# Unit plan for the last hidden-column group of the down projection: which k-tile pairs take the seven-product scheme, and the order of units in its two blocks

A Trainium2 kernel in Tile, reviewed for correctness before it was run.

## The reference

~~~python
import math
import jax, jax.numpy as jnp
from jax import lax
import numpy as np
D_MODEL = 2048
BATCH = 1
SEQ = 256
DEPTH = 1
CHUNK = 64
Q_BLOCK = 128
ATT_HEADS = 4
ATT_HEAD_DIM = 128
ATT_V_DIM = 2 * ATT_HEAD_DIM
ATT_WIDTH = ATT_HEADS * ATT_V_DIM
ROPE_THETA = 10000.0
CONV_CH = D_MODEL - ATT_WIDTH
CONV_WIDTH = 31
QK_COLS = ATT_HEADS * 2 * ATT_HEAD_DIM
IN_COLS = 2 * QK_COLS + ATT_WIDTH + 2 * CONV_CH
MIX_WIDTH = ATT_WIDTH + CONV_CH
FFN_HIDDEN = int(math.ceil(8 * D_MODEL / 3 / 256) * 256)
EPS = 1e-6
LN_EPS = 1e-5
kernel_name = "hybrid_diffattn_conformerconv_block"
def rms_norm(x, g, eps=EPS):
    xf = x.astype(jnp.float32)
    y = xf * lax.rsqrt(jnp.mean(xf * xf, axis=-1, keepdims=True) + eps)
    return (y * g.astype(jnp.float32)).astype(x.dtype)
def layer_norm(x, g, b, eps=LN_EPS):
    xf = x.astype(jnp.float32)
    mu = jnp.mean(xf, axis=-1, keepdims=True)
    var = jnp.mean(jnp.square(xf - mu), axis=-1, keepdims=True)
    y = (xf - mu) * lax.rsqrt(var + eps)
    return (y * g.astype(jnp.float32) + b.astype(jnp.float32)).astype(x.dtype)
def rope_tables(seq, dim):
    inv_freq = ROPE_THETA ** (-jnp.arange(0, dim, 2, dtype=jnp.float32) / dim)
    ang = jnp.arange(seq, dtype=jnp.float32)[:, None] * inv_freq[None, :]
    ang = jnp.concatenate([ang, ang], axis=-1)
    return jnp.cos(ang), jnp.sin(ang)
def apply_rope(t, cos, sin):
    half = t.shape[-1] // 2
    t1, t2 = t[..., :half], t[..., half:]
    rot = jnp.concatenate([-t2, t1], axis=-1)
    c = cos[None, :, None, None, :].astype(t.dtype)
    s = sin[None, :, None, None, :].astype(t.dtype)
    return t * c + rot * s
def diff_attention(q, k, v, lam):
    B, S, H, _, d = q.shape
    E = v.shape[-1]
    nb = S // Q_BLOCK
    scale = 1.0 / math.sqrt(d)
    qb = q.reshape(B, nb, Q_BLOCK, H, 2, d).transpose(1, 0, 2, 3, 4, 5)
    key_chunk = jnp.arange(S) // CHUNK
    def one_block(args):
        q_blk, i = args
        q_chunk = (i * Q_BLOCK + jnp.arange(Q_BLOCK)) // CHUNK
        s = jnp.einsum('bqhcd,bkhcd->bhcqk', q_blk, k).astype(jnp.float32) * scale
        mask = key_chunk[None, :] <= q_chunk[:, None]
        s = jnp.where(mask[None, None, None], s, -jnp.inf)
        p = jax.nn.softmax(s, axis=-1)
        w = p[:, :, 0] - lam * p[:, :, 1]
        return jnp.einsum('bhqk,bkhe->bqhe', w.astype(v.dtype), v)
    out = lax.map(one_block, (qb, jnp.arange(nb)))
    return out.transpose(1, 0, 2, 3, 4).reshape(B, S, H, E)
def causal_depthwise_conv(u, w, b):
    y = lax.conv_general_dilated(
        u, w.astype(u.dtype), window_strides=(1,), padding=[(CONV_WIDTH - 1, 0)],
        dimension_numbers=('NWC', 'WIO', 'NWC'), feature_group_count=u.shape[-1])
    return y + b.astype(u.dtype)
def setup_inputs(seed: int = 0) -> dict:
    key = jax.random.key(seed)
    ks = jax.random.split(key, 20)
    f32 = jnp.float32
    L = DEPTH
    d = ATT_HEAD_DIM
    nrm = lambda k, shape, s: jax.random.normal(k, shape, f32) * s
    return {
        "x": jax.random.normal(ks[0], (BATCH, SEQ, D_MODEL), f32),
        "norm1_g": 1.0 + nrm(ks[1], (L, D_MODEL), 0.02),
        "w_in": nrm(ks[2], (L, D_MODEL, IN_COLS), D_MODEL ** -0.5),
        "q_norm_g": 1.0 + nrm(ks[3], (L, d), 0.02),
        "k_norm_g": 1.0 + nrm(ks[4], (L, d), 0.02),
        "lambda_q1": nrm(ks[5], (L, d), 0.1),
        "lambda_k1": nrm(ks[6], (L, d), 0.1),
        "lambda_q2": nrm(ks[7], (L, d), 0.1),
        "lambda_k2": nrm(ks[8], (L, d), 0.1),
        "subln_g": 1.0 + nrm(ks[9], (L, ATT_V_DIM), 0.02),
        "conv_w": nrm(ks[10], (L, CONV_WIDTH, 1, CONV_CH), CONV_WIDTH ** -0.5),
        "conv_b": nrm(ks[11], (L, CONV_CH), 0.02),
        "conv_ln_g": 1.0 + nrm(ks[12], (L, CONV_CH), 0.02),
        "conv_ln_b": nrm(ks[13], (L, CONV_CH), 0.02),
        "w_out": nrm(ks[14], (L, MIX_WIDTH, D_MODEL), MIX_WIDTH ** -0.5),
        "norm2_g": 1.0 + nrm(ks[15], (L, D_MODEL), 0.02),
        "w_gate": nrm(ks[16], (L, D_MODEL, FFN_HIDDEN), D_MODEL ** -0.5),
        "w_up": nrm(ks[17], (L, D_MODEL, FFN_HIDDEN), D_MODEL ** -0.5),
        "w_down": nrm(ks[18], (L, FFN_HIDDEN, D_MODEL), FFN_HIDDEN ** -0.5),
    }
def reference(x, norm1_g, w_in, q_norm_g, k_norm_g, lambda_q1, lambda_k1,
              lambda_q2, lambda_k2, subln_g, conv_w, conv_b, conv_ln_g,
              conv_ln_b, w_out, norm2_g, w_gate, w_up, w_down):
    B, S, D = x.shape
    H, d = ATT_HEADS, ATT_HEAD_DIM
    cos, sin = rope_tables(S, d)
    h = x
    for l in range(DEPTH):
        lambda_init = 0.8 - 0.6 * math.exp(-0.3 * l)
        xn = rms_norm(h, norm1_g[l])
        proj = jnp.einsum('bsd,dn->bsn', xn, w_in[l].astype(xn.dtype))
        q, k, v, ga, gg = jnp.split(
            proj, np.cumsum([QK_COLS, QK_COLS, ATT_WIDTH, CONV_CH]).tolist(), axis=-1)
        q = q.reshape(B, S, H, 2, d)
        k = k.reshape(B, S, H, 2, d)
        v = v.reshape(B, S, H, ATT_V_DIM)
        q = apply_rope(rms_norm(q, q_norm_g[l]), cos, sin)
        k = apply_rope(rms_norm(k, k_norm_g[l]), cos, sin)
        lam = (jnp.exp(jnp.sum(lambda_q1[l].astype(jnp.float32) * lambda_k1[l].astype(jnp.float32)))
               - jnp.exp(jnp.sum(lambda_q2[l].astype(jnp.float32) * lambda_k2[l].astype(jnp.float32)))
               + lambda_init)
        att = diff_attention(q, k, v, lam)
        att = rms_norm(att, subln_g[l]) * (1.0 - lambda_init)
        att = att.reshape(B, S, ATT_WIDTH)
        u = ga * jax.nn.sigmoid(gg)
        u = causal_depthwise_conv(u, conv_w[l], conv_b[l])
        u = jax.nn.silu(layer_norm(u, conv_ln_g[l], conv_ln_b[l]))
        mixed = jnp.concatenate([att, u], axis=-1)
        h = h + jnp.einsum('bsm,md->bsd', mixed, w_out[l].astype(mixed.dtype))
        hn = rms_norm(h, norm2_g[l])
        a = jnp.einsum('bsd,df->bsf', hn, w_gate[l].astype(hn.dtype))
        bu = jnp.einsum('bsd,df->bsf', hn, w_up[l].astype(hn.dtype))
        h = h + jnp.einsum('bsf,fd->bsd', jax.nn.silu(a) * bu, w_down[l].astype(hn.dtype))
    return h
_drawn_inputs = setup_inputs
def setup_inputs(seed=0):
    import zlib
    import numpy as np
    out = dict(_drawn_inputs(seed))
    spreads = {}
    factors = {'norm1_g': 2.857,
     'q_norm_g': 5.88,
     'k_norm_g': 5.66,
     'lambda_k2': 3.823,
     'subln_g': 5.333,
     'conv_b': 3.369,
     'conv_ln_g': 6.362,
     'conv_ln_b': 7.004,
     'norm2_g': 4.373}
    for name, (base, spread) in spreads.items():
        noise = np.random.default_rng([zlib.crc32(name.encode()), seed]).standard_normal(out[name].shape)
        drawn = base * np.exp(spread * noise) if base else spread * noise
        out[name] = __import__('jax').numpy.asarray(drawn.astype(out[name].dtype))
    for name, factor in factors.items():
        out[name] = (out[name] * factor).astype(out[name].dtype)
    return out
~~~

## The kernel before

This version passed the check below.

Parts that the change does not touch are left out, as marked.

~~~python
import bisect
import math
from collections import deque
from contextlib import ExitStack
import numpy as np
import concourse.bass as bass
import concourse.tile as tile
from concourse import mybir
from concourse.masks import make_identity
from concourse._compat import with_exitstack
F32 = mybir.dt.float32
F32R = mybir.dt.float32r
AF = mybir.ActivationFunctionType
ALU = mybir.AluOpType
AX = mybir.AxisListType
P = 128
D = 2048
S = 256
NM = S // P
CHUNK = 64
H = 4
DH = 128
E = 2 * DH
CC = 1024
NCT = CC // P
W = 31
FF = 5632
KD = D // P
N = 512
LINE = 128
EPS = 1e-6
LN_EPS = 1e-5
LAMBDA_INIT = 0.8 - 0.6 * math.exp(0.0)
THETA = 10000.0
MASKED = -3.0e38
ROWS = (("norm1_g", "g1", KD), ("norm2_g", "g2", KD), ("subln_g", "sg", 2),
        ("conv_b", "cb", NCT), ("conv_ln_g", "lg", NCT), ("conv_ln_b", "lb", NCT))
VECS = ("q_norm_g", "k_norm_g", "lambda_q1", "lambda_k1", "lambda_q2", "lambda_k2")
NR = sum(n for _, _, n in ROWS)
AT = {key: sum(n for _, _, n in ROWS[:i]) for i, (_, key, _) in enumerate(ROWS)}
NK = 2
WARM = 17
XPARTS = (range(0, 1), range(1, 2)) + tuple(range(k, k + 2) for k in range(2, 16, 2))
CONV_BLOCKS = (2, 2, 2, 2)
H_FROM = 5
AHEAD = 2
ROUND_AHEAD, MINUS_AHEAD = 3, 5
RAW_BUFS = 4
AUX = 4
MINUS_FROM = 8
LAG = (3, 2, 6)
HL_BUFS = 4
KTILE_US = 1.30
TAP_US = 0.396
CHAIN_US = 0.127
LO_US = 0.568
FGROUPS = (4, 4, 3)
HK = KD // 2
NS = 4
REST = [k for k in range(KD) if k % HK >= NS]
TWOS = [tuple(REST[i : i + 2]) for i in range(0, len(REST), 2)]
ORDER = "sgGsgGsUUsUu"
FIRST = "gugusGsUsGsU"
Q1, Q6, Q7, Q5, Q2, Q4, Q3, QX = range(8)
PRODUCTS = ((Q6, 5, 1), (Q7, 6, 2), (Q5, 4, 3), (Q1, 0, 5), (Q2, 1, 6), (Q4, 2, 0), (Q3, 3, 4))
DOWN = (dict(pairs=((1, 0), (1, 1), (2, 0)), order=("sgGsgGgsuUuUu",) * 2),
        dict(pairs=((4, 0), (4, 1), (5, 0)), order=("sgGsgGgsuUuUu",) * 2),
        dict(pairs=((8, 0), (8, 1), (9, 0)), order=("sGsGgsUUu", "sGsGGsUUu")))
RAW_AHEAD = 5
LOAD_AHEAD, DMA_AHEAD, SUMS_AHEAD, HI_AHEAD, LO_AHEAD = 9, 5, 5, 4, 3
BLOCKS = 2 * KD + 1
TO_TRANSPOSE = 5
def rope_constants():
    inv = np.float32(THETA) ** (-np.arange(0, DH, 2, dtype=np.float32) / np.float32(DH))
    ang = np.arange(S, dtype=np.float32)[:, None] * inv[None, :].astype(np.float32)
    c, s = np.cos(ang), np.sin(ang)
    return np.ascontiguousarray(
        np.stack([np.concatenate([c, c], -1), np.concatenate([-s, s], -1)], 1).astype(np.float32)
    )
@with_exitstack
def tile_block(
    ctx: ExitStack,
    tc: tile.TileContext,
    x, xt, conv_w, vecs, rope, wts, out, placed_at,
):
    nc = tc.nc
    PSUM = bass.MemoryType.PSUM
    act, dve, pool, pe, sp = nc.scalar, nc.vector, nc.gpsimd, nc.tensor, nc.sync
    const = ctx.enter_context(tc.tile_pool(name="const", bufs=1))
    wp = ctx.enter_context(tc.tile_pool(name="wp", bufs=4))
    early = ctx.enter_context(tc.tile_pool(name="early", bufs=2))
    prestack = ExitStack()
    pre = prestack.enter_context(tc.tile_pool(name="pre", bufs=2))
    once = prestack.enter_context(tc.tile_pool(name="once", bufs=1))
    small = prestack.enter_context(tc.tile_pool(name="small", bufs=4))
    acc_ps = ctx.enter_context(tc.tile_pool(name="acc", bufs=4, space=PSUM))
    aux_ps = ctx.enter_context(tc.tile_pool(name="aux", bufs=AUX, space=PSUM))
    h = [pre.tile([P, D], F32, tag=f"h{m}", name=f"h{m}", bufs=1) for m in range(NM)]
    rstd2 = [const.tile([P, 1], F32, tag=f"rstd2_{m}", name=f"rstd2_{m}") for m in range(NM)]
    ident = const.tile([P, P], F32, tag="ident", name="ident")
    make_identity(nc, ident)
    arena = [const.tile([P, BLOCKS, P], F32R, tag=f"l{x}", name=f"l{x}") for x in ("hi", "lo")]
    neghalf = once.tile([P, 8], F32, tag="neghalf", name="neghalf")
    pool.memset(neghalf, -0.5)
    def warm_up(n):
        warm = aux_ps.tile([P, N], F32, tag="aux", name="ps_warm")
        for _ in range(n):
            pe.transpose(warm[:, :P], ident, ident)
    warm_up(WARM)
    cols = once.tile([P, NR], F32, tag="cols", name="cols")
    halves_of_x = [early.tile([P, HK, S], F32, tag="wb", name="xt") for _ in range(2)]
    def x_load(ks, queue):
        i, k = divmod(ks[0], HK)
        n = len(ks)
        queue.dma_start(out=halves_of_x[i][:, k : k + n].rearrange("p k s -> p (k s)"),
                        in_=xt[:, NR + ks[0] * S : NR + (ks[0] + n) * S])
    head = pre.tile([P, NK * N], F32, tag="lod", name="head", bufs=1)[:, : NR + S]
    act.dma_start(out=head, in_=xt[:, : NR + S])
    x_load(XPARTS[1], act)
    pool.tensor_scalar(cols, head[:, :NR], 1.0, 0.0, ALU.mult, ALU.add)
    act.copy(small.tile([P, 8], F32, tag="rsq", name="first"), neghalf)
    def col(key, k):
        return cols[:, AT[key] + k : AT[key] + k + 1]
    cw = pre.tile([P, LINE * 2], F32, tag="cw", name="cw", bufs=1)[:, : NCT * W].rearrange("p (c w) -> p c w", c=NCT)
    gcs = {}
    neg_lam = once.tile([P, 1], F32, tag="neg_lam", name="neg_lam")
    rt = pre.tile([P, NM, 2, DH], F32, tag="vb", name="rt")
    gb = pre.tile([P, 2, DH], F32, tag="att", name="gb", bufs=4)
    lamv = pre.tile([P, 4, DH], F32, tag="vc", name="lamv")
    def late_loads():
        sp.dma_start(out=cw.rearrange("p c w -> p (c w)"), in_=conv_w)
        for t, v in ((gb, vecs[:2]), (lamv, vecs[2:])):
            sp.dma_start(out=t, in_=v.rearrange("(o v) d -> o v d", o=1).to_broadcast(list(t.shape)))
        sp.dma_start(out=rt, in_=rope.rearrange("(m p) c d -> p m c d", p=P))
    def late_constants():
        late_loads()
        while not normed:
            yield
        yield from lag(16)
        act.mul(cols[:, AT["sg"] : AT["sg"] + 2], cols[:, AT["sg"] : AT["sg"] + 2], 1.0 - LAMBDA_INIT)
        act.mul(gb[:, 0, :], gb[:, 0, :], 1.0 / math.sqrt(DH))
        hd = DH // 2
        for i, key in enumerate("qk"):
            for m in range(NM):
                t = pre.tile([P, 2, DH], F32, tag=f"gcs{key}{m}", name=f"gcs{key}{m}", bufs=1)
                pool.tensor_tensor(t[:, 0, :], rt[:, m, 0, :], gb[:, i, :], ALU.mult)
                pool.tensor_tensor(t[:, 1, :hd], rt[:, m, 1, :hd], gb[:, i, hd:], ALU.mult)
                pool.tensor_tensor(t[:, 1, hd:], rt[:, m, 1, hd:], gb[:, i, :hd], ALU.mult)
                gcs[key, m] = t
        lp = pre.tile([P, 2, DH], F32, tag="att", name="lp", bufs=4)
        for i in range(2):
            pool.tensor_tensor(lp[:, i, :], lamv[:, 2 * i, :], lamv[:, 2 * i + 1, :], ALU.mult)
        yield from lag(4)
        dve.tensor_reduce(ls, lp, AX.X, ALU.add)
    ls = once.tile([P, 2], F32, tag="ls", name="ls")
    def negative_lambda():
        le = once.tile([P, 2], F32, tag="le", name="le")
        act.activation(le, ls, AF.Exp)
        pool.tensor_tensor(neg_lam, le[:, 1:2], le[:, 0:1], ALU.subtract)
        pool.tensor_scalar(neg_lam, neg_lam, 1.0, -LAMBDA_INIT, ALU.mult, ALU.add)
    def rsqrt_mean(dst, ss, n, eps):
        k = dst.shape[-1]
        t = small.tile([P, 8], F32, tag="rsq", name="rsq")
        pool.tensor_scalar(t[:, :k], ss, 1.0 / n, eps, ALU.mult, ALU.add)
        pool.tensor_tensor(dst, t[:, :k], neghalf[:, :k], ALU.pow)
    slot = [0]
    halves = {}
    def lhs_pair(pfx, k):
        if k % 2 == 0:
            halves[pfx] = lhs_two(pfx, k)
        return tuple(t[:, k % 2, :] for t in halves[pfx])
    def lhs_two(pfx, k):
        at = slot[0] % (KD // 2) * 4
        slot[0] += 1
        return arena_two(at)
    def arena_two(at):
        return tuple(a[:, at : at + 4].rearrange("p (k m) c -> p k (m c)", k=2) for a in arena)
    def split_scaled(pair, src, scale):
        hi, lo = pair
        act.activation(hi, src, AF.Copy, scale=scale)
        dve.scalar_tensor_tensor(lo, src, scale, hi.bitcast(F32), ALU.mult, ALU.subtract)
    running = []
    def start(gen):
        running.append(gen)
    def resume():
        for g in list(running):
            if next(g, StopIteration) is StopIteration:
                running.remove(g)
    def lag(n):
        for _ in range(n):
            yield
    held = [0]
    def room(n, hold=0):
        while held[0] + n > AUX:
            yield
        held[0] += hold
    side = []
    credit = [0.0]
    turn = [0]
    def spend(us):
        credit[0] -= us
    def run_side():
        credit[0] = min(credit[0] + KTILE_US, KTILE_US)
        while side and credit[0] > 0:
            side_step()
    def side_step():
        two = side[:2]
        turn[0] += 1
        q = two[turn[0] % len(two)]
        spend(TAP_US if len(two) > 1 else TAP_US + CHAIN_US)
        q.popleft()()
        if not q:
            side.remove(q)
    chunks = []
    before = {}
    def block(w, cols, ks, xs, done=None, bkey=None, first=True, last=True, spare=False, cuts=()):
        ks = list(ks)
        cols = [(cols, N)] if isinstance(cols, int) else cols
        width = sum(n for _, n in cols)
        bkey = bkey if bkey is not None else ("b", len(chunks))
        i = 0
        cuts = list(cuts)
        while i < len(ks):
            part = ks[i : i + (cuts.pop(0) if cuts else NK * N // width)]
            i += len(part)
            chunks.append(dict(w=w, k0=part[0], nk=len(part), cols=cols, width=width, xs=xs, bkey=bkey,
                               first=part[0] == ks[0] and first, last=last and i == len(ks),
                               done=done if i == len(ks) else None, spare=spare, by_dma=False,
                               load=load_chunk, round=round_chunk,
                               split=split_chunk, multiply=multiply))
    next_weight = [0]
    def weights(parts):
        n = sum(w for _, _, _, w in parts)
        src = wts[next_weight[0] : next_weight[0] + P * n].rearrange("(p n) -> p n", n=n)
        placed_at.append((next_weight[0], n, parts))
        next_weight[0] += P * n
        return src
    def load_chunk(c):
        view = lambda t: t.rearrange("p (k n) -> p k n", n=c["width"])[:, : c["nk"]]
        c["view"] = view
        if c.get("spare_raw"):
            c["raw"] = view(early.tile([P, 4 * N], F32, tag="wb", name="raw")[:, : NK * N])
        else:
            c["raw"] = view(wp.tile([P, NK * N], F32, tag="raw", name="raw", bufs=RAW_BUFS))
        ks = c["ks"] if "ks" in c else range(c["k0"], c["k0"] + c["nk"])
        c["src"] = src = weights([(c["w"], k, col, n) for k in ks for col, n in c["cols"]])
        sp.dma_start(out=c["raw"].rearrange("p k n -> p (k n)"), in_=src)
    def minus_chunk(c):
        c["lo"] = c["view"](pre.tile([P, NK * N], F32R, tag="lod", name="lod", bufs=1))
        act.activation(c["lo"], c["raw"], AF.Copy, scale=-1.0)
        pool.dma_start(out=c["lo"].rearrange("p k n -> p (k n)"), in_=c["src"].bitcast(F32R), accum_op=ALU.add)
    def round_chunk(c):
        c["hi"] = c["view"](wp.tile([P, NK * N], F32R, tag="whi", name="whi", bufs=HL_BUFS))
        act.copy(c["hi"], c["raw"])
        if c["by_dma"]:
            c["lo"] = c["view"](wp.tile([P, NK * N], F32R, tag="wlo", name="wlo", bufs=HL_BUFS))
            act.activation(c["lo"], c["raw"], AF.Copy, scale=-1.0)
            pool.dma_start(out=c["lo"].rearrange("p k n -> p (k n)"), in_=c["src"].bitcast(F32R), accum_op=ALU.add)
    def split_chunk(c):
        if "lo" not in c:
            c["lo"] = c["view"](wp.tile([P, NK * N], F32R, tag="wlo", name="wlo", bufs=HL_BUFS))
            dve.tensor_tensor(c["lo"], c["raw"], c["hi"].bitcast(F32), ALU.subtract)
            spend(LO_US * c["nk"] * c["width"] / N)
    def operand(xs, k):
        while (pair := xs(k)) is None:
            while side:
                side_step()
            resume()
        return pair
    accs = {}
    def multiply(c):
        hi, lo = c["hi"], c["lo"]
        key = c["bkey"]
        if c["first"]:
            if c["spare"]:
# ... lines 276 to 278 left out
                accs[key] = [aux_ps.tile([P, N], F32, tag="aux", name="acc") for _ in range(NM)]
            else:
                accs[key] = [acc_ps.tile([P, N], F32, tag="acc", name="acc") for _ in range(NM)]
# ... lines 282 to 365 left out
    def run_chunks():
        n = len(chunks)
        pair_at.extend(i for i, c in enumerate(chunks) if "sides" in c)
        two_at.extend(i for i, c in enumerate(chunks) if "kind" in c and "sides" not in c)
        at = dict(part=0, dma=0, sums=0, round=0, minus=0, raw=0)
        first = next(i for i, c in enumerate(chunks) if "kind" in c)
        def until(what, do, stop, only=lambda c: True, may=lambda i: True):
# ... lines 373 to 399 left out
    rstd1 = [once.tile([P, 1], F32, tag=f"rstd1_{m}", name=f"rstd1_{m}") for m in range(NM)]
    ss1 = [small.tile([P, D // N], F32, tag=f"ss1_{m}", name=f"ss1_{m}", bufs=1) for m in range(NM)]
    def square_sum(src, accum, **kw):
        junk = pre.tile([P, N], F32, tag="junk", name="junk", bufs=1)
# ... lines 404 to 414 left out
    def x_rest():
# ... lines 416 to 425 left out
        for m in range(NM):
            ss = small.tile([P, 1], F32, tag="ss1", name="ss1")
# ... lines 428 to 432 left out
    NB = N // P
    HN = N // 2
    UP = NB * (S + W - 1)
    upad = [pre.tile([P, -(-UP // LINE) * LINE], F32, tag=f"upad{b}", name=f"upad{b}", bufs=1)[:, :UP].rearrange(
# ... lines 437 to 439 left out
    y = pre.tile([P, NCT, S], F32, tag="y", name="y", bufs=1)
    def glu_done(c0, nct, ps):
# ... lines 442 to 446 left out
        for m in range(NM):
            sig.append(pre.tile([P, HN], F32, tag="p1", name="sig"))
# ... lines 449 to 451 left out
        for m in range(NM):
            u = pre.tile([P, HN], F32, tag="wt", name="u", bufs=4)
# ... lines 454 to 458 left out
        pt = aux_ps.tile([P, 2, S], F32, tag="aux", name="ps_u")
# ... lines 460 to 479 left out
    stats = [small.tile([P, 2, dve.BN_STATS_DIM], F32, tag=f"stats{m}", name=f"stats{m}", bufs=1) for m in range(NM)]
    mixc = {}
    mixa = {}
    def conv_back(b):
# ... lines 484 to 486 left out
        for m in range(NM):
            pt = aux_ps.tile([P, N], F32, tag="aux", name="ps_y")
# ... lines 489 to 504 left out
        act.activation(small.tile([P, 8], F32, tag="rsq", name="first"), neghalf, AF.Silu)
        mv = small.tile([P, NM, 2], F32, tag="mv", name="mv", bufs=1)
        for m in range(NM):
            dve.bn_aggr(mv[:, m, :], stats[m].rearrange("p a b -> p (a b)"))
        lnr = small.tile([P, NM], F32, tag="lnr", name="lnr", bufs=1)
        rsqrt_mean(lnr, mv[:, :, 1], 1.0, LN_EPS)
        lnb = small.tile([P, NM], F32, tag="lnb", name="lnb", bufs=1)
# ... lines 512 to 519 left out
        for b in range(2):
            for t in range(NB // 2):
                yield from room(1)
                pt = aux_ps.tile([P, 2, S], F32, tag="aux", name="ps_ln")
# ... lines 524 to 527 left out
                for j in range(2):
                    ct = b * NB + 2 * t + j
                    z = pre.tile([P, N], F32, tag="va", name="z")[:, :S]
                    act.activation(z, pt[:, j, :], AF.Silu, bias=col("lb", ct), scale=col("lg", ct))
                    hi = pre.tile([P, S], F32R, tag="mchi", name=f"mchi{ct}", bufs=NCT)
                    lo = pre.tile([P, S], F32R, tag="mclo", name=f"mclo{ct}", bufs=NCT)
# ... lines 534 to 538 left out
    v_sb = [pre.tile([P, H * E], F32, tag=f"v{m}", name=f"v{m}", bufs=1) for m in range(NM)]
    qkT = {key: pre.tile([P, 2 * H, S], F32, tag=f"{key}T", name=f"{key}T", bufs=1) for key in "qk"}
# ... lines 541 to 554 left out
    def qk_rows(key, b, m, ps):
        G = N // DH
        spend(1.65)
        ss = small.tile([P, G], F32, tag="ssq", name="ssq")
        for j in range(G):
            square_sum(ps[:, j * DH : (j + 1) * DH], ss[:, j : j + 1], scale=rstd1[m])
        f = small.tile([P, G], F32, tag="fq", name="fq")
# ... lines 562 to 564 left out
        qn = pre.tile([P, G, DH], F32, tag="va", name="qn")
# ... lines 566 to 568 left out
        t1 = pre.tile([P, G, DH], F32, tag="vb", name="t1")
        t2 = pre.tile([P, G, DH], F32, tag="vc", name="t2")
# ... lines 571 to 579 left out
        pt = aux_ps.tile([P, G, P], F32, tag="aux", name="ps_qk")
# ... lines 581 to 585 left out
    def attend_scores(hd):
# ... lines 587 to 589 left out
        for m in range(NM):
            L = (m + 1) * P
            sc = aux_ps.tile([P, 2, S], F32, tag="aux", name="ps_s")
# ... lines 593 to 599 left out
        for m in range(NM):
            L = (m + 1) * P
            sc = scs[m]
            dve.memset(sc[:CHUNK, :, L - CHUNK : L], MASKED)
            nmx = small.tile([P, 2], F32, tag="nmx", name="nmx")
# ... lines 605 to 608 left out
        for m in range(NM):
            L = (m + 1) * P
            pr = pre.tile([P, 2, S], F32, tag="pr", name="pr", bufs=4)
            sm = small.tile([P, 2], F32, tag="sm", name="sm")
# ... lines 613 to 620 left out
        for m in range(NM):
            r = small.tile([P, 2], F32, tag="r", name="r")
            dve.reciprocal(r, sms[m])
            a1 = small.tile([P, 1], F32, tag="a1", name="a1")
# ... lines 625 to 630 left out
        for m in range(NM):
            L = (m + 1) * P
            p1 = pre.tile([P, S], F32, tag="p1", name="p1")
# ... lines 634 to 637 left out
        for m in range(NM):
            L = (m + 1) * P
            wt = pre.tile([P, S], F32, tag="wt", name="wt", bufs=4)
# ... lines 641 to 645 left out
        pt = aux_ps.tile([P, 3, P], F32, tag="aux", name="ps_wt")
# ... lines 647 to 659 left out
    def attend_values(hd):
# ... lines 661 to 666 left out
        o = aux_ps.tile([P, NM, E], F32, tag="aux", name="ps_o")
# ... lines 668 to 672 left out
        ss = small.tile([P, NM], F32, tag="sso", name="sso")
        for m in range(NM):
            square_sum(o[:, m, :], ss[:, m : m + 1])
        r = small.tile([P, NM], F32, tag="ro", name="ro")
        rsqrt_mean(r, ss, E, EPS)
        yield from lag(2)
        for m in range(NM):
            at_ = pre.tile([P, E], F32, tag="att", name="att", bufs=4)
# ... lines 681 to 685 left out
        pt = aux_ps.tile([P, 2, S], F32, tag="aux", name="ps_at")
# ... lines 687 to 689 left out
        pairs = [lhs_pair("a", 2 * hd + e) if hd >= 2 else tuple(
            pre.tile([P, S], F32R, tag=t, name=t, bufs=4) for t in ("mahi", "malo")) for e in range(2)]
        for e, (hi, _) in enumerate(pairs):
            act.activation(hi, pt[:, e, :], AF.Copy, scale=col("sg", e))
        for e, (hi, lo) in enumerate(pairs):
            dve.scalar_tensor_tensor(lo, pt[:, e, :], col("sg", e), hi.bitcast(F32), ALU.mult, ALU.subtract)
            mixa[2 * hd + e] = hi, lo
# ... lines 697 to 699 left out
    ss2 = [once.tile([P, 4], F32, tag=f"ss2_{m}", name=f"ss2_{m}") for m in range(NM)]
    def out_done(n, ps):
# ... lines 702 to 709 left out
        for t in range(0, N // P, 2):
            k = n * (N // P) + t
            yield from room(1)
            pt = aux_ps.tile([P, 2, S], F32, tag="aux", name="ps_h")
# ... lines 714 to 716 left out
            if k % HK == 0:
                hn.append(early.tile([P, HK, S], F32, tag="wb", name="hn"))
# ... lines 719 to 729 left out
        if n == D // N - 1:
            yield
            for m in range(NM):
                ss = small.tile([P, 1], F32, tag="ssh", name="ssh")
# ... lines 734 to 738 left out
            ffn["pool"] = fp = ctx.enter_context(tc.tile_pool(name="ffn", bufs=1))
            spare_lhs.extend(fp.tile([P, 2, 2, S], F32R, tag=f"a{x}", name=f"a{x}") for x in ("hi", "lo"))
# ... lines 741 to 744 left out
    def silu_done(ps):
        yield
        for m in range(NM):
            sil[m] = ffn["pool"].tile([P, N], F32, tag=f"sum{m}", name="sil")
            act.activation(sil[m], ps[m], AF.Silu, scale=rstd2[m])
    def up_done(j, ps):
        fp = ffn["pool"]
        aa = []
        for m in range(NM):
            a = fp.tile([P, N], F32, tag=f"sum{2 + m}", name="a")
# ... lines 755 to 759 left out
        for t in range(NB // 2):
            pts.append(acc_ps.tile([P, 2, S], F32, tag="acc", name="ps_a"))
# ... lines 762 to 776 left out
    def place(g):
        pairs = DOWN[g]["pairs"]
        at = 7 * len(pairs)
        fhi, flo = (a[:, :at].rearrange("p (f q) c -> p f q c", f=7) for a in arena)
        twos = [(j, t) for j in range(sum(FGROUPS[:g]), sum(FGROUPS[: g + 1])) for t in range(2) if (j, t) not in pairs]
        free = [arena_two(i) for i in range(at, BLOCKS - 3, 4)]
        free += [tuple(a[:, i] for a in spare_lhs) for i in range(2)]
        assert len(free) >= len(twos)
        down[g] = dict(forms=(fhi, flo), pairs=pairs, twos=twos, at=dict(zip(twos, free)), ready=set())
    down = {}
    spare_lhs = []
    def transposed(j, aa):
# ... lines 789 to 792 left out
        for t in range(N // P // 2):
            pt = aux_ps.tile([P, 2, S], F32, tag="aux", name="ps_a")
            transpose_two(pt, aa, t)
            if (j, t) in d["pairs"]:
                yield from pair_forms(j, t, pt)
            else:
                hi, lo = d["at"][j, t]
                if j == FF // N - 1:
                    a = ffn["pool"].tile([P, 2, S], F32, tag=f"sum{2 * t}", name="ac")
# ... lines 802 to 808 left out
    def pair_forms(j, t, pt):
        fp = ffn["pool"]
        q = down[group_of(j)]["pairs"].index((j, t))
        fhi, flo = (f[:, :, q] for f in down[group_of(j)]["forms"])
        a = fp.tile([P, 2, NM, P], F32, tag="sum0", name="af")
# ... lines 814 to 818 left out
        f = fp.tile([P, 4, P], F32, tag="sum2", name="fs")
# ... lines 820 to 830 left out
    def make_forms():
        fp = ffn["pool"]
        load_pair(chunks[pair_at[0]])
        rep = fp.tile([P, S], F32, tag="sum1", name="rep")
# ... lines 835 to 837 left out
        ps = aux_ps.tile([P, N], F32, tag="aux", name="ps_r")
# ... lines 839 to 841 left out
        rb = fp.tile([P, S], F32, tag="sum2", name="rb")
# ... lines 843 to 850 left out
        chi = fp.tile([P, 2 * nr, S], F32R, tag="chi", name="chi")
        clo = fp.tile([P, 2 * nr, S], F32R, tag="clo", name="clo")
# ... lines 853 to 864 left out
        fhi = fp.tile([P, 7, NS, P], F32R, tag="fhi", name="fhi")
        flo = fp.tile([P, 7, NS, P], F32R, tag="flo", name="flo")
        f = fp.tile([P, 7, NS, P], F32, tag="wh", name="sums", bufs=2)[:, :4]
# ... lines 868 to 885 left out
    def load_pair(c):
# ... lines 887 to 889 left out
        if c is chunks[pair_at[0]]:
            c["b"] = ffn["pool"].tile([P, 7, N], F32, tag="wl", name="wb0", bufs=2)[:, :4]
            queue = pool
        else:
            c["b"] = early.tile([P, 4, N], F32, tag="wb", name="wb")
        src = weights([(w, k, col, N) for w, col in c["sides"] for k in c["ks"]])
        queue.dma_start(out=c["b"].rearrange("p k n -> p (k n)"), in_=src)
    def pair_sums(c):
        b = c["b"]
        c["t"] = t = ffn["pool"].tile([P, 4, N], F32, tag="wt", name="wt")
# ... lines 900 to 902 left out
    def round_raw(c):
        if "hi" not in c:
            c["hi"] = ffn["pool"].tile([P, 7, N], F32R, tag="wh", name="wh", bufs=2)
# ... lines 906 to 909 left out
    def split_pair(c):
        c["lo"] = ffn["pool"].tile([P, 7, N], F32R, tag="wl", name="wl", bufs=2)
        dve.tensor_tensor(c["lo"][:, 4:], c["b"][:, 1:], c["hi"][:, 4:].bitcast(F32), ALU.subtract)
        dve.tensor_tensor(c["lo"][:, :4], c["t"], c["hi"][:, :4].bitcast(F32), ALU.subtract)
    def sum_bank(c, i):
        sums = c["sums"]
        if i not in sums:
            tag, pool_ = ("acc", acc_ps) if i < 4 else ("aux", aux_ps)
            sums[i] = pool_.tile([P, N], F32, tag=tag, name=f"q{i}")
        return sums[i]
    def multiply_pair(c):
# ... lines 921 to 924 left out
        for n, (q, f, w) in enumerate(products):
# ... lines 926 to 930 left out
            if n == 0 and c["done"]:
                halfway["w1"] = ffn["pool"].tile([P, N], F32, tag="sum0", name="sum0")
# ... lines 933 to 938 left out
    def multiply_two(c):
# ... lines 940 to 969 left out
        if c["done"]:
            start(c["done"](c["sums"]))
    def fast_block(order, side_u, side_g, pairs, twos, **kw):
        units, sums = [], {}
        left = dict(s=list(pairs), g=list(twos), u=list(twos))
        for unit in order:
            kind = unit.lower()
            p, ks = left[kind].pop(0)
            c = dict(kind=kind, sums=sums, done=None, first={}, last={}, p=p, ks=ks, by_dma=unit.isupper(), **kw)
            if kind == "s":
                c.update(sides=(side_u, side_g), load=load_pair, round=round_pair, split=split_pair,
# ... lines 981 to 991 left out
        return units
    def gate_up_block(j, order):
        units = fast_block(order, ("w_up", j * N), ("w_gate", j * N), [(k, (k, k + HK)) for k in range(NS)],
                           [(None, ks) for ks in TWOS], ready=lambda c: "hi" in forms,
                           forms=lambda: (forms["hi"], forms["lo"]),
# ... lines 997 to 999 left out
    def down_block(g, n):
        last = g == len(FGROUPS) - 1 and n == D // N - 2
        ks = lambda jt: (jt[0] * (N // P) + 2 * jt[1], jt[0] * (N // P) + 2 * jt[1] + 1)
        pairs = DOWN[g]["pairs"]
        twos = [(j, t) for j in range(sum(FGROUPS[:g]), sum(FGROUPS[: g + 1])) for t in range(2) if (j, t) not in pairs]
        units = fast_block(DOWN[g]["order"][n // 2], ("w_down", n * N), ("w_down", (n + 1) * N),
                           [(q, ks(jt)) for q, jt in enumerate(pairs)], [(jt, ks(jt)) for jt in twos],
                           ready=lambda c: g in down and (pairs[c["p"]] if c["kind"] == "s" else c["p"]) in down[g]["ready"],
                           forms=lambda: down[g]["forms"],
                           plain=lambda c: [tuple(t[:, i, :] for t in down[g]["at"][c["p"]]) for i in range(2)])
# ... lines 1010 to 1013 left out
    def bank_sums(q):
        fp = ffn["pool"]
        w1 = halfway.pop("w1")
        u2, u3, w4 = (fp.tile([P, N], F32, tag=f"sum{i}", name=f"sum{i}") for i in range(1, 4))
# ... lines 1018 to 1041 left out
    def down_products(n, q, last):
        so_far = None
        if last:
            so_far = ffn["pool"].tile([P, 4, N], F32, tag="wt", name="so_far")[:, :NM]
# ... lines 1046 to 1073 left out
    QC, KC, VC, AC, GC = 0, 1024, 2048, 3072, 4096
# ... lines 1075 to 1116 left out
_FLAT = {"x": (S, D)}
_WEIGHTS = {"w_in": (D, 5120), "w_out": (D, D), "w_gate": (D, FF), "w_up": (D, FF), "w_down": (FF, D)}
def kernel(**inputs):
# ... lines 1120 to 1133 left out
    for name, a in given.items():
        a = np.ascontiguousarray(a)
        arrays[f"in_{name}_dram"] = a
        args.append(nc.dram_tensor(f"in_{name}_dram", a.shape, mybir.dt.from_np(a.dtype), kind="ExternalInput").ap())
    args.append(nc.dram_tensor("out_0_dram", (S, D), F32, kind="ExternalOutput").ap())
# ... lines 1139 to 1149 left out
~~~

## The change

The down projection handles the hidden columns in groups. Some two-tile units use a seven-product scheme on a 2×2 blocking and the others use plain multiplies. The last group has six such units, and this version moves a fourth, `(10, 0)`, to the seven-product scheme, leaving two plain units. Both blocks get new order strings that put the units depending on the newest columns late and choose which plain units get their low part by accumulating DMA. The aim is fewer tensor-engine products near the end of the kernel.

~~~diff
--- before.py
+++ after.py
@@ -64,9 +64,9 @@
 Q1, Q6, Q7, Q5, Q2, Q4, Q3, QX = range(8)
 PRODUCTS = ((Q6, 5, 1), (Q7, 6, 2), (Q5, 4, 3), (Q1, 0, 5), (Q2, 1, 6), (Q4, 2, 0), (Q3, 3, 4))
 DOWN = (dict(pairs=((1, 0), (1, 1), (2, 0)), order=("sgGsgGgsuUuUu",) * 2),
         dict(pairs=((4, 0), (4, 1), (5, 0)), order=("sgGsgGgsuUuUu",) * 2),
-        dict(pairs=((8, 0), (8, 1), (9, 0)), order=("sGsGgsUUu", "sGsGGsUUu")))
+        dict(pairs=((8, 0), (8, 1), (9, 0), (10, 0)), order=("sGsUsgsu", "sGsgssUu")))
 RAW_AHEAD = 5
 LOAD_AHEAD, DMA_AHEAD, SUMS_AHEAD, HI_AHEAD, LO_AHEAD = 9, 5, 5, 4, 3
 BLOCKS = 2 * KD + 1
 TO_TRANSPOSE = 5
~~~

## The check

The check is the build for the chip, then a run in the instruction-level simulator with its race detector on. The run must end, and the outputs must be finite and agree with the reference within bounds. The ways it can end:

A. it passes
B. a data race: two accesses to the same memory (SBUF, PSUM or DRAM) that nothing orders, a PSUM bank conflict among them
C. a semaphore race: a wait that different increments can meet, or an increment or clear that is not ordered with a wait and can change what the wait sees
D. deadlock or hang: instructions wait on each other for ever, whether the build finds the cycle, the simulator stops, or the run times out
E. NaN or inf turns up in an output or on the way
F. wrong values: finite, but they differ from the reference by more than the check allows
G. a read of memory that was never written or still holds another tile's data, or an access out of bounds
H. the build refuses the kernel: no space, an operand or instruction that the hardware rules do not allow, or a check of the builder such as low-precision accumulation
I. the chip stops the program with an error

## The review, before the run

**Unit counts.** Group 2 covers j = 8, 9, 10, so it has six (j, t). With four pairs, `twos` is (9,1), (10,1). `fast_block` pops one entry per letter. "sGsUsgsu" has 4 s, 2 g, 2 u; "sGsgssUu" has 4 s, 2 g, 2 u. Nothing is popped from an empty list or left over. `order[n // 2]` takes 0 and 1. Safe.

**Arena layout.** `at = 7 * len(pairs)` is 28. `a[:, :at]` splits as f=7, q=4, using blocks 0..27. `range(28, BLOCKS - 3, 4)` is range(28, 30, 4), one entry covering blocks 28..31 of 33. With two `spare_lhs` there are three free places for two units, so the assert holds. (9,1) gets blocks 28..31 and (10,1) gets the first spare. Neither overlaps the forms. Earlier readers in group 1 are ordered by tracked write-after-read on the same tiles.

**Weight stream.** Each pair loads 2 sides × 2 tiles; each plain unit loads two tiles for g and two for u. The old plan is 3·4 + 3·4 = 24 tiles per block and the new is 4·4 + 2·4 = 24. `placed_at` records the order as built, so packing follows the new order.

**Bank completion.** Every earlier order puts all g units before the last s; both new strings do too (g at 1, 5 with last s at 6; g at 1, 3 with last s at 5). A u before the last s already occurs in `ORDER`, and a single unit after the last s occurs in `FIRST`. All strings still end in a plain u.

**Weight buffers.** `wh` and `wl` have two slots and `wt` one. With `HI_AHEAD` 4, the new sequence has s at 0, 2, 4, 6, 8, 10, 12, 13, so at most three pairs fall in a five-unit window. `FIRST` already has that density. Over `SUMS_AHEAD` the window 8..13 holds four pairs against one `wt`, more than before, but slots are handed on in consumption order, so this costs waiting rather than a cycle. `so_far` takes `wt` after the last sums.

**Readiness.** In the first block (10,1) is first needed at unit 5 and (10,0) at unit 6; formerly they were needed at 4 and 3. `transposed` does t=0 before t=1.

**Least trusted place: j = 10 through `pair_forms`.** The `sum` tags have one slot each. `aa[0]` sits in `sum1`; `f` in `pair_forms` takes `sum2`; for j = 10, t = 1 the copy `ac` is `sum2` again. The chain is: `f` is written and read into the forms, then `ac` empties the second transpose bank. No link points backwards.

PSUM matters here: the Trainium skill's "PSUM — Partial Sum Buffer" gives eight banks, and acc 4 + aux 4 use them all. If `yield from pair_forms` let Q2, Q4, Q3 and QX all take aux before the t=1 transpose tile, the block would stall. The yields inside `pair_forms` and `transposed` are not shown. However, j = 9 already has a pair at t=0 and a plain unit at t=1, followed by a block beginning s, g, and it passed. The new part is `ac` waiting on `f`, plus a form write into the arena while the down block reads q = 0..2.

From `PRODUCTS`, the four sums appear to be forms 3..6. Written for q=3, they span blocks 15..27. Even a coarse overlap test would tie them only to s0's reads at blocks 16, 20, 24 and s1's at 17, 21, 25, which are the Q5, Q6, Q7 products on acc banks. Those do not wait for aux, so no cycle closes.

**Numerics.** One more unit per block uses the seven-product scheme with the same high/low split; the extra cancellation is small next to what already passes.

**Uninitialised reads and races.** `ready` gates each unit on its forms being emitted. No manual semaphores change, and no tile shape or tag changes.

Chances: A 75%, B 2%, C 1%, D 12%, E 1%, F 4%, G 2%, H 2%, I 1%.

Forecast: A.

## The result

The version deadlocked.

~~~text
DeadlockException: Deadlock detected!
Tile ps_a_8430 (needed by I-8431, InstMatmult from kernel.py::774) is waiting for a slot of tag 'aux' of pool 'aux' (bufs=4); all of that tag's slots are held by q4_8307, q5_8311, q6_8315, q7_8402.
Tile wb_8461 (needed by I-8462, InstDMACopy from kernel.py::896) is waiting for a slot of tag 'wb' (without tag= or offset=, a tile's tag is its name) of pool 'early' (bufs=2); all of that tag's slots are held by wb_8328, wb_8396.
Tile wh_8421 (needed by I-8422, InstTensorCopy from kernel.py::906) is waiting for a slot of tag 'wh' (without tag= or offset=, a tile's tag is its name) of pool 'ffn' (bufs=2); all of that tag's slots are held by wh_8288, wh_8355.
If the tiles on a line above must be live at the same time, raise bufs= for their tag or give some of them another tag.
  line 1140, in kernel: with tile.TileContext(nc) as tc, tc.manual_schedule():
~~~

## The repair

A later version passed the same check. Against the failing version:

~~~diff
--- before.py
+++ after.py
@@ -59,19 +59,19 @@
 NS = 4
 REST = [k for k in range(KD) if k % HK >= NS]
 TWOS = [tuple(REST[i : i + 2]) for i in range(0, len(REST), 2)]
 ORDER = "sgGsgGsUUsUu"
 FIRST = "gugusGsUsGsU"
 Q1, Q6, Q7, Q5, Q2, Q4, Q3, QX = range(8)
 PRODUCTS = ((Q6, 5, 1), (Q7, 6, 2), (Q5, 4, 3), (Q1, 0, 5), (Q2, 1, 6), (Q4, 2, 0), (Q3, 3, 4))
 DOWN = (dict(pairs=((1, 0), (1, 1), (2, 0)), order=("sgGsgGgsuUuUu",) * 2),
         dict(pairs=((4, 0), (4, 1), (5, 0)), order=("sgGsgGgsuUuUu",) * 2),
-        dict(pairs=((8, 0), (8, 1), (9, 0), (10, 0)), order=("sGsUsgsu", "sGsgssUu")))
+        dict(pairs=((8, 0), (8, 1), (9, 0), (10, 0)), order=("sGsgssUu",) * 2))
 RAW_AHEAD = 5
 LOAD_AHEAD, DMA_AHEAD, SUMS_AHEAD, HI_AHEAD, LO_AHEAD = 9, 5, 5, 4, 3
 BLOCKS = 2 * KD + 1
 TO_TRANSPOSE = 5
 def rope_constants():
     inv = np.float32(THETA) ** (-np.arange(0, DH, 2, dtype=np.float32) / np.float32(DH))
     ang = np.arange(S, dtype=np.float32)[:, None] * inv[None, :].astype(np.float32)
     c, s = np.cos(ang), np.sin(ang)
     return np.ascontiguousarray(
~~~

## Why

The fault is the first order string of the last group, `"sGsUsgsu"`. It puts the first u unit at place 3, ahead of the last g at place 5 and of `(10, 0)` at place 6.

**Who holds the banks.** `sum_bank` places sums 0 to 3 in `acc` and 4 to 7 in `aux`. By `Q1, Q6, Q7, Q5, Q2, Q4, Q3, QX = range(8)`, the aux sums are Q2, Q4, Q3 and QX.

`PRODUCTS` ends with Q2, Q4, Q3, so the block's first s unit opens q4, q5 and q6. Their numbers 8307, 8311 and 8315 follow one another in steps of four, as one run of products would. QX is not in `PRODUCTS`, so by the printed code a plain unit opens it. It appears as q7_8402, much later.

**Which kind opens QX.** `multiply_two` is left out, but the two versions answer this. The failing and repaired strings share units 0 to 2 (s, G, s) and first differ at place 3, U against g. If G opened QX, the repaired block would also have four aux sums from place 1, before (10,1) is first needed at place 3. That points to u as the opener.

**Code order in the failing block:**
- Unit 0 opens q4, q5 and q6.
- Unit 3 (U, tile (9,1)) opens q7. All four `aux` slots are now taken.
- The transpose tile ps_a_8430 is written after q7_8402. Units 0 to 2 need both halves of j = 8 and (9,1), and `transposed` does t = 0 before t = 1, so this is one of j = 10.
- Units 5, 6 and 7 use (10,1), (10,0) and (10,1).
- `start(c["done"](c["sums"]))`, at the end of `multiply_two`, starts reads of the sums, and the block's last unit is a u. What `multiply_pair` reads earlier, through `halfway`, is left out.

The holders stand before the waiter. ps_a waits for a slot of q4 to q7. Those sums wait for units 5 to 7. Those units need the operands of j = 10, which ps_a holds up. This is a cycle in the order as written; how much of it is data alone depends on which half ps_a is.

Nothing at the allocation prevents it. `sum_bank` has no `room` call, and the loop in `transposed` goes straight to `pt = aux_ps.tile(...)`.

**The other two lines.** The `wh` and `wb` waits are pair units' buffers queued behind the stalled units. Neither tag is needed to close the cycle.

**Why the earlier order passed.** `"sGsGgsUUu"` needs (10,0) at place 3 and (10,1) at place 4, with the first U at place 6. Both transposes were therefore written while only three sums held aux.

**The repair.** `order=("sGsgssUu",) * 2` changes only the first block's string. The g at place 3 now needs (10,1), and its `ready` test asks for that tile. The wait itself is left out for these units; `operand` shows the pattern for ordinary ones: it calls `resume()` until the pair exists. Both halves of j = 10 thus pass through the one free aux slot before U at place 6 opens QX. This cures the cycle.

The second block's string is unchanged. The fourth pair `(10, 0)` also stays, so the arena layout and the number of pairs are not the fault by themselves. Nor is marking a u as `U`.

The tool's hint to raise `bufs=` has no room here for `aux`. The Trainium skill's "PSUM — Partial Sum Buffer" gives eight banks, and `acc` 4 plus `aux` 4 use them all.

**Not settled:** whether ps_a_8430 is the t = 0 or the t = 1 tile, which units own the listed `wh` and `wb` tiles, and the text of `multiply_two`.

## On a chip

The build refused the kernel, so nothing reached a chip. The cycle is nevertheless real: by the Trainium skill's PSUM page there are eight banks, all eight would hold open sums, and the sums could not finish without the transpose that needs a bank. A program forced into this order with waits would therefore hang; that rests on the page and the tool message, and was not run.

## The review in hindsight

The review came close. It wrote that if "Q2, Q4, Q3 and QX all take aux before the t=1 transpose tile", the block "would stall". It then dropped this with "j = 9 already has a pair at t=0 and a plain unit at t=1, followed by a block beginning s, g, and it passed." That precedent does not cover the new order: every earlier down string puts all its g units before the first u, and `"sGsUsgsu"` does not.

The wrong invariant appears under bank completion: "Every earlier order puts all g units before the last s". The one that mattered for this block was all g before the first u. "A u before the last s already occurs in `ORDER`" was taken as cover, but in `ORDER` too every g precedes every u. `FIRST` does mix them, but it belongs to the gate and up block of j = 1, and the transposes of j = 0 before it take `acc` tiles in `up_done`, not `aux`.

The review also had the numbers in hand. It found (10,1) "first needed at unit 5 and (10,0) at unit 6", formerly 4 and 3, but did not set them beside the first U: place 3 now, place 6 before. It also never asked which kind of plain unit opens QX, the fourth and last aux sum. The deadlock chance of 12% was too low with that question open.

## What to carry to other kernels

When a unit order changes, list for each unit which accumulator banks it opens and where they close. Then find every temporary tile of the same tag written between the two, and check that a slot is left for it at that place. If the release of every holder of a full tag depends on such a temporary, the full tag is a cycle and not a delay. A passing precedent says little on this point unless it has the same order of bank opening against operand readiness.
